# A change to a kernel

A Trainium2 kernel in raw Bass. Each change is traced through the code before it is run; then its result is given, and at the end why.

## The inputs

From the reference program:

~~~python
D_MODEL = 1024
BATCH = 1
SEQ = 1024
DEPTH = 1
CHUNK = 64
HEAD_DIM = 64
RWKV_HEADS = 8
D_RWKV = RWKV_HEADS * HEAD_DIM
SB_HEADS = 8
D_SB = SB_HEADS * HEAD_DIM
DECAY_LORA = 64
AAA_LORA = 64
GATE_LORA = 128
D_FF = 4 * D_MODEL
Q_BLOCK = 128
DEEPNORM_ALPHA = (2.0 * DEPTH) ** 0.25
DEEPNORM_BETA = (8.0 * DEPTH) ** -0.25
LN_EPS = 1e-5
ADALN_EPS = 1e-6
GN_EPS = 64e-5
RW_SIZES = (D_RWKV, D_RWKV, D_RWKV, DECAY_LORA, AAA_LORA, GATE_LORA)
REST_SIZES = (D_SB, D_SB, D_SB, D_MODEL, D_MODEL)
D_SHIFT = sum(RW_SIZES)
D_IN = D_SHIFT + sum(REST_SIZES)
kernel_name = 'rwkv7_stickbreaking_hybrid_deepnorm_adaln'
_drawn_inputs = setup_inputs
def setup_inputs(seed: int = 0) -> dict:
    key = jax.random.key(seed)
    ks = jax.random.split(key, 28)
    nrm = lambda i, shape, s: jax.random.normal(ks[i], shape, jnp.float32) * s
    L = DEPTH
    beta = DEEPNORM_BETA
    col_scale = jnp.concatenate([
        jnp.ones((2 * D_RWKV,), jnp.float32), jnp.full((D_RWKV,), beta, jnp.float32),
        jnp.ones((DECAY_LORA + AAA_LORA + GATE_LORA + 2 * D_SB,), jnp.float32),
        jnp.full((D_SB,), beta, jnp.float32), jnp.ones((2 * D_MODEL,), jnp.float32)])
    return {
        'x': nrm(0, (BATCH, SEQ, D_MODEL), 1.0),
        'c': nrm(1, (BATCH, D_MODEL), 1.0),
        'w_ada': nrm(2, (L, D_MODEL, 6 * D_MODEL), D_MODEL ** -0.5),
        'b_ada': nrm(3, (L, 6 * D_MODEL), 0.02),
        'w_in': nrm(4, (L, D_MODEL, D_IN), D_MODEL ** -0.5) * col_scale,
        'mu_shift': jax.random.uniform(ks[5], (L, D_SHIFT), jnp.float32),
        'rw_w0': jax.random.uniform(ks[6], (L, D_RWKV), jnp.float32, -6.0, 1.0),
        'rw_w2': nrm(7, (L, DECAY_LORA, D_RWKV), 0.1 * DECAY_LORA ** -0.5),
        'rw_a0': nrm(8, (L, D_RWKV), 0.5),
        'rw_a2': nrm(9, (L, AAA_LORA, D_RWKV), 0.5 * AAA_LORA ** -0.5),
        'rw_g2': nrm(10, (L, GATE_LORA, D_RWKV), GATE_LORA ** -0.5),
        'rw_kk': 0.85 + nrm(11, (L, D_RWKV), 0.05),
        'rw_ka': 1.0 + nrm(12, (L, D_RWKV), 0.05),
        'rw_rk': nrm(13, (L, RWKV_HEADS, HEAD_DIM), 0.1),
        'rw_gn_g': 1.0 + nrm(14, (L, D_RWKV), 0.05),
        'rw_gn_b': nrm(15, (L, D_RWKV), 0.02),
        'w_branch_a': nrm(16, (L, D_RWKV, D_MODEL), beta * D_RWKV ** -0.5),
        'w_branch_b': nrm(17, (L, D_SB, D_MODEL), beta * D_SB ** -0.5),
        'w_out': nrm(18, (L, D_MODEL, D_MODEL), beta * D_MODEL ** -0.5),
        'ln1_g': 1.0 + nrm(19, (L, D_MODEL), 0.05),
        'ln1_b': nrm(20, (L, D_MODEL), 0.02),
        'w_ff1': nrm(21, (L, D_MODEL, D_FF), beta * D_MODEL ** -0.5),
        'b_ff1': nrm(22, (L, D_FF), 0.02),
        'w_ff2': nrm(23, (L, D_FF, D_MODEL), beta * D_FF ** -0.5),
        'b_ff2': nrm(24, (L, D_MODEL), 0.02),
        'ln2_g': 1.0 + nrm(25, (L, D_MODEL), 0.05),
        'ln2_b': nrm(26, (L, D_MODEL), 0.02),
    }
def setup_inputs(seed=0):
    import zlib
    import numpy as np
    out = dict(_drawn_inputs(seed))
    spreads = {}
    factors = {'b_ada': 5.811,
     'rw_w2': 8.0,
     'rw_a0': 5.136,
     'rw_a2': 4.366,
     'rw_kk': 5.751,
     'rw_ka': 5.86,
     'rw_rk': 2.719,
     'rw_gn_g': 22.148,
     'rw_gn_b': 61.392,
     'ln1_b': 2.959,
     'b_ff1': 8.0,
     'b_ff2': 5.849,
     'ln2_b': 2.806}
    for name, (base, spread) in spreads.items():
        noise = np.random.default_rng([zlib.crc32(name.encode()), seed]).standard_normal(out[name].shape)
        drawn = base * np.exp(spread * noise) if base else spread * noise
        out[name] = __import__('jax').numpy.asarray(drawn.astype(out[name].dtype))
    for name, factor in factors.items():
        out[name] = (out[name] * factor).astype(out[name].dtype)
    return out
~~~

## The kernel

This version passes the check below. Parts that the changes do not touch are left out, as marked.

~~~python
from contextlib import ExitStack
import numpy as np
import concourse.bass as bass
from concourse import mybir
F32 = mybir.dt.float32
BF16 = mybir.dt.bfloat16
ALU = mybir.AluOpType
ACT = mybir.ActivationFunctionType
ds = bass.ds
P = 128
SEQ = 1024
D = 1024
KT = D // P
TT = SEQ // P
HALF = 512
DR = 512
PAIRS = DR // P
HD = 64
# ... lines 19 to 61 left out
class Turn:
# ... lines 63 to 70 left out
    def after(self):
        if not self.f:
            return Turn(self.p, self.dp, 1, self.n)
        return None if isinstance(self.p, int) and self.p + self.dp == self.n - 1 else Turn(self.p, self.dp + 1, 0, self.n)
# ... lines 75 to 89 left out
def first_weights(nc, tag, buffers, source):
    stage, hi, lo = buffers
    s_in, s_hi, s_lo = ([nc.alloc_semaphore(f"{tag}_first_{n}{u}") for u in range(len(stage))] for n in ("in", "hi", "lo"))
# ... lines 93 to 105 left out
def split_stream(es, nc, tag, count, units, source, w_used, buffers=None):
    stage, hi, lo = buffers or weight_buffers(es, nc, tag, units)
    done = 0 if buffers is None else 1
# ... lines 109 to 119 left out
    def load(sp):
        with sp.Fori(done, count) as i:
            load_step(sp, i)
    st = Net()
    def split_hi(act, i, u):
        act.wait_ge(loaded[u], (i + (1 - done)) * (16 * len(source(u, 0))))
        act.wait_ge(w_used[u], i + 1)
        act.activation(hi[u][:], stage[u][:], ACT.Copy).then_inc(hi_ready[u], 1)
    def cut_lo(pool, i, u):
        pool.wait_ge(hi_ready[u], i + (1 - done))
        pool.tensor_tensor(lo[u][:], stage[u][:], hi[u][:], ALU.subtract).then_inc(lo_ready[u], 1)
    def split_lo(pool, first=True):
        if first:
            credit(pool, st.free)
# ... lines 134 to 136 left out
    st.stage, st.hi, st.lo, st.loaded, st.hi_ready, st.lo_ready = stage, hi, lo, loaded, hi_ready, lo_ready
    st.load_step, st.free = load_step, lo_ready * (1 + done)
    st.load, st.split_hi, st.split_lo, st.cut_lo = load, split_hi, split_lo, cut_lo
    return st
# ... lines 141 to 150 left out
ADA = {n: i * KT for i, n in enumerate(("sh1", "sc1", "g1", "sh2", "sc2", "g2"))}
ADA_PARTS = 6 * D // HALF
CPH = HALF // P
def phase_start(nc, g, a):
    with ExitStack() as es:
        sb = lambda n, s, d=F32: es.enter_context(nc.sbuf_tensor(n, s, d))
        psum = lambda n, w=HALF: es.enter_context(nc.psum_tensor(n, [P, w], F32))
        sem = lambda n: nc.alloc_semaphore(n)
        rows, crows = sb("rows", [P, P]), sb("crows", [KT, P])
        s_in, s_tr, s_zero, s_one, s_cols, s_tab = (sem(f"par_{n}") for n in "in tr zero one cols tab".split())
# ... lines 161 to 165 left out
        s_const = sem("par_const")
# ... lines 167 to 173 left out
        s_wada = [sem(f"ada_in{n}") for n in range(early)]
        s_acc, s_sum = ([sem(f"ada_{n}{u}") for u in range(2)] for n in "acc sum".split())
        s_sig, s_sil, s_step, s_ada, s_wlate, s_late, s_lstep, s_lsum, s_lada = (
            sem(f"ada_{n}") for n in "sig sil step ada wlate late lstep lsum lada".split())
# ... lines 178 to 181 left out
        x = [(g.c_hi, g.c_lo)[t // 4][:].rearrange("p a n -> p (a n)").bitcast(F32)[:, (t % 4) * D:(t % 4 + 1) * D] for t in range(TT)]
        st, mv, rs = sb("st", [P, TT, 2, 6]), sb("mv", [P, TT, 2]), sb("rs", [P, TT, 2])
        hf = [sb(f"hf{u}", [P, HALF]) for u in range(NB)]
        s_x = [sem(f"h_x{t}") for t in range(TT)]
        s_st, s_mv, s_sd, s_rs, s_xn, s_turn, s_hf, s_hi, s_lo0, s_lo1 = (
            sem(f"h_{n}") for n in "st mv sd rs xn turn hf hi lo0 lo1".split())
        pieces = [(kt, h) for k0 in (0, KT // 2) for h in range(2) for kt in range(k0, k0 + KT // 2)]
        NH = len(pieces)
        w_used, s_raw, s_diff, s_shift = ([sem(f"zs_{n}{u}") for u in range(2)] for n in "used raw diff shift".split())
        s_pad = sem("zs_pad")
# ... lines 192 to 200 left out
        def _(sp):
# ... lines 202 to 204 left out
            for t in range(TT):
# ... lines 206 to 228 left out
        def _(pe):
# ... lines 230 to 237 left out
            def turn(n):
                kt, h = pieces[n]
                pe.wait_ge(s_xn, 4 * h + 4)
# ... lines 241 to 280 left out
        def _(act):
            cc = ROWS["c"][0]
            def normalise(t):
                act.wait_ge(s_rs, 2 * t + 2)
                act.activation(x[t], x[t], ACT.Identity, bias=rs[:, t, 1:2], scale=rs[:, t, 0:1]).then_inc(s_xn, 1)
            act.wait_ge(s_const, 16)
            for t in range(TT):
                act.wait_ge(s_mv, t + 1)
                act.activation(rs[:, t, 0:1], mv[:, t, 1:2], ACT.Sqrt, bias=g.misc(2)).then_inc(s_sd, 1)
                if t:
                    normalise(t - 1)
            normalise(TT - 1)
# ... lines 293 to 295 left out
            for n in range(NH):
# ... lines 297 to 302 left out
                act.activation(hf[n % NB][:], h_ps[n % NB], ACT.Identity, bias=g.ada[:, ADA["sh1"] + kt:ADA["sh1"] + kt + 1],
# ... lines 304 to 318 left out
        def _(dve):
# ... lines 320 to 324 left out
            def accumulate(buf, u, step, before, done):
                for kt in range(KT):
                    src, c = wst[buf][:, kt, :], g.csil[:, kt:kt + 1]
                    if kt:
                        dve.wait_ge(step, before + kt)
                        op = dve.scalar_tensor_tensor(acc[u][:], src, c, acc[u][:], ALU.mult, ALU.add)
                    else:
                        op = dve.tensor_scalar(acc[u][:], src, c, None, ALU.mult)
                    op.then_inc(done if kt == KT - 1 else step, 1)
# ... lines 334 to 338 left out
            def finish(n):
# ... lines 340 to 342 left out
                dve.scalar_tensor_tensor(g.ada[:, at:at + CPH], ada_ps[n % 2][:, 0:CPH], one,
                                         g.cols[:, b_at + at:b_at + at + CPH], ALU.add, ALU.add).then_inc(s_ada, 1)
            def normalise(t):
                dve.wait_ge(s_sd, t + 1)
                dve.reciprocal(rs[:, t, 0:1], rs[:, t, 0:1]).then_inc(s_rs, 1)
                dve.wait_ge(s_rs, 2 * t + 1)
                dve.scalar_tensor_tensor(rs[:, t, 1:2], mv[:, t, 0:1], -1.0, rs[:, t, 0:1], ALU.mult, ALU.mult).then_inc(s_rs, 1)
            for t in range(TT):
                dve.wait_ge(s_x[t], 16)
                for h in range(2):
                    dve.bn_stats(st[:, t, h, :], x[t][:, h * HALF:(h + 1) * HALF]).then_inc(s_st, 1)
                dve.wait_ge(s_st, 2 * t + 2)
                dve.bn_aggr(mv[:, t, :], st[:, t, :, :].rearrange("p a b -> p (a b)")).then_inc(s_mv, 1)
                if t:
                    normalise(t - 1)
            normalise(TT - 1)
# ... lines 359 to 362 left out
            dve.tensor_scalar(g.cols[:, at8 + 7:at8 + 8 * PAIRS:8], g.cols[:, ka:at8 + 8 * PAIRS:8], -1.0, 1.0, ALU.mult, ALU.add).then_inc(s_tab, 1)
# ... lines 364 to 386 left out
            with dve.Fori(0, steps) as i:
# ... lines 388 to 390 left out
                for u in range(2):
                    dve.wait_ge(s_raw[u], i + 2)
                    dve.tensor_tensor(diff[u][:], raw[u][:, 0:SEQ], raw[u][:, 1:SEQ + 1], ALU.subtract).then_inc(s_diff[u], 1)
                    if u == 0:
                        dve.wait_ge(s_lsum, i + 1)
                        dve.tensor_tensor(g.ada[:, ds(i * CPH + early * CPH, CPH)], ada_ps[early % 2][:, 0:CPH],
                                          g.cols[:, ds(i * CPH + (b_at + early * CPH), CPH)], ALU.add).then_inc(s_lada, 1)
                    dve.wait_ge(s_diff[u], i + 1)
                    dve.scalar_tensor_tensor(g.z[:, ds(i * 2 + u, 1), :].rearrange("p a n -> p (a n)"), diff[u][:],
                                             g.cols[:, ds(i * 2 + (mu + u), 1)],
                                             raw[u][:, 1:SEQ + 1], ALU.mult, ALU.add).then_inc(s_shift[u], 1)
# ... lines 402 to 404 left out
            dve.tensor_scalar(v, v, 1.0, None, ALU.add).then_inc(s_ada, 1)
# ... lines 406 to 444 left out
def phase_stick(nc, g, a):
    with ExitStack() as es:
        sb = lambda n, s, d=F32: es.enter_context(nc.sbuf_tensor(n, s, d))
        sem = lambda n: nc.alloc_semaphore(n)
        v = values(g)
        qk = [g.z[:, 4 + b, :] for b in range(2)]
        vs = sb("vs", [P, TT, P])
# ... lines 452 to 458 left out
        w_used = [sem(f"sb_used{u}") for u in range(2)]
        s_one, s_qk, s_vs, s_z, s_sig, s_scan, s_att, s_tr, s_pv, s_ohi, s_olo = (
            sem(f"sb_{n}") for n in "one qk vs z sig scan att tr pv ohi olo".split())
        s_tre = [sem(f"sb_tre{b}") for b in range(2)]
        units = [(e, i) for i in range(TT) for e in range(2)]
        NU = len(units)
        LAST = NU - 1
        s_half = sem("sb_half")
# ... lines 467 to 472 left out
        load_next, split_next, cut_next, _ = first_weights(nc, "mg", g.merge_buffers, merge_source(a))
# ... lines 474 to 577 left out
        def _(act):
# ... lines 579 to 607 left out
            def pair(p, first, last):
# ... lines 609 to 616 left out
                for x in (2, 3):
                    half(p, x)
                    if last:
                        split_next(act, x - 2)
                    else:
                        ws.split_hi(act, p + 1, halves[x][0])
                for n in range(LAST):
# ... lines 624 to 626 left out
                    if n == 2 and last:
                        split_next(act, 2)
# ... lines 629 to 668 left out
def phase_recurrence(nc, g, a):
    with ExitStack() as es:
        sb = lambda n, s=(P, HALF), d=F32: es.enter_context(nc.sbuf_tensor(f"rec_{n}", list(s), d))
        sem = lambda n: nc.alloc_semaphore(f"rws_{n}")
        NB, NT, NC = 8, 4, 8
# ... lines 674 to 676 left out
        sg, av, cum, eN, kkr, tmp, k2 = (sb(n) for n in "sg av cum eN kkr tmp k2".split())
# ... lines 678 to 681 left out
        bt, kt_, bh, kh, vt = (sb(n) for n in "bt kt bh kh vt".split())
        bn, kn, vn = (sb(n, (P, NT, P)) for n in "bn kn vn".split())
# ... lines 684 to 686 left out
        X, T, TTr = sb("X", (P, NB, P)), sb("T", (P, NB, P)), sb("TT", (P, NB, P))
        gt, st, sbd = sb("gt", (P, NC, P)), sb("st", (P, NC + 1, HD)), sb("sbd", (P, NC, P))
# ... lines 689 to 692 left out
        names = ("wa gs th zero pc pt lora sg a kkr sq ss rk cum cumE t k2 ssm rt rn kk aN eI eN eE wc AT RT VT BT KT BhT KhT "
                 "M1 M1e pair TT0 M2 M2e nat natE mv mvE T1 T1e X Xe TX T Tt Tte u ue nu wm tw pq Z ze G ge H Yl S0 S sbd ch Y "
                 "vw vhi vlo vmm vout ysb mean yc sqy var sd ri bo bv gm y1 y2 y3 y4 yhi ylo").split()
        s = {n: sem(n) for n in names}
# ... lines 697 to 699 left out
        load_next, split_next, cut_next, _ = first_weights(nc, "sb", qk_buffers(g), qk_source(a))
# ... lines 701 to 709 left out
        def wait(eng, t, name, k=1, j=None):
# ... lines 711 to 730 left out
        def _(pool):
# ... lines 732 to 758 left out
            def turn(t):
                front(t.after(), t)
# ... lines 761 to 767 left out
        def _(act):
            act.activation(th[0:LORA_W, :], th[0:LORA_W, :], ACT.Tanh).then_inc(s["th"], 1)
            act.activation(zgs, zgs, ACT.Sigmoid).then_inc(s["th"], 1)
            def front1(t):
# ... lines 772 to 777 left out
                act.activation(sg[:], F[0][:], ACT.Sigmoid, bias=col(W0)).then_inc(s["sg"], 1)
                wait(act, t, "lora", 2)
                act.activation(av[:], F[1][:], ACT.Sigmoid, bias=col(A0)).then_inc(s["a"], 1)
# ... lines 781 to 797 left out
            def tail1(t):
# ... lines 799 to 801 left out
                for e in range(2):
                    r = slice(HD * e, HD * e + HD)
                    act.activation(sbd[r, :, r], st[r, 0:NC, :], ACT.Copy).then_inc(s["sbd"], 1)
# ... lines 805 to 814 left out
            def tail4(t):
                if t is not None:
                    wait(act, t, "var")
                    act.activation(ysb[:], T0[:], ACT.Sqrt, bias=g.misc(4), scale=1.0 / HD).then_inc(s["sd"], 1)
# ... lines 819 to 827 left out
            def turn(t):
                last, nxt = t.before(), t.after()
# ... lines 830 to 839 left out
                wait(act, t, "mv")
# ... lines 841 to 869 left out
            def epilogue(t):
                for tt in range(TT):
                    if 2 <= tt < 7:
                        (tail1, tail2, tail3, tail4, tail5)[tt - 2](t)
                    if tt >= 6:
                        split_next(act, tt - 6)
# ... lines 876 to 880 left out
        def _(dve):
# ... lines 882 to 892 left out
            def front2(t):
# ... lines 894 to 896 left out
                dve.tensor_tensor_scan(cum[:], g.reset[:], sg[:], 0.0, ALU.mult, ALU.add).then_inc(s["cum"], 1)
                wait(dve, t, "a")
                dve.tensor_scalar(k2[:], av[:], col(KA), col(OMKA), ALU.mult, ALU.add).then_inc(s["t"], 1)
# ... lines 900 to 927 left out
            def chain0(t):
# ... lines 929 to 931 left out
                if t.f:
                    dve.tensor_copy(st[:, 0, :], st[:, NC, :]).then_inc(s["S0"], 1)
                else:
                    dve.memset(st[:, 0, :], 0.0).then_inc(s["S0"], 1)
                wait(dve, t, "S0")
            def chain(t, c):
# ... lines 938 to 940 left out
                dve.scalar_tensor_tensor(st[:, c + 1, :], st[:, c, :], wc[t.f][:, c:c + 1], T0[:, c * HD:(c + 1) * HD],
                                         ALU.mult, ALU.add).then_inc(s["S"], 1)
            def tail1(t):
# ... lines 944 to 949 left out
                dve.scalar_tensor_tensor(yc[:], T0[:], -1.0 / HD, ysb[:], ALU.mult, ALU.add).then_inc(s["yc"], 1)
# ... lines 951 to 955 left out
            def tail3(t):
                if t is None:
                    return
                wait(dve, t, "sd")
# ... lines 960 to 964 left out
                dve.tensor_scalar(yc[:], yc[:], pt[:, 0:1], pt[:, 1:2], ALU.mult, ALU.add).then_inc(s["y2"], 1)
            def tail4(t):
# ... lines 967 to 970 left out
                dve.tensor_tensor(yc[:], yc[:], rk[t.f][:], ALU.add).then_inc(s["y3"], 1)
# ... lines 972 to 976 left out
            def masked(t, x, src, dst, done):
                blk = 4 * (x % 2) + 2 * (x // 2)
                wait(dve, t, src, 4, x + 1)
                dve.tensor_tensor(dst[:, blk:blk + 2, :, :], M[x][:].rearrange("p (j x n) -> p j x n", x=2, n=P), masks, ALU.mult).then_inc(s[done], 1)
            def turn(t):
                last, nxt = t.before(), t.after()
# ... lines 983 to 991 left out
                dve.tensor_tensor(TTr[:], TTr[:], full("ident", NB), ALU.add).then_inc(s["TT0"], 1)
# ... lines 993 to 997 left out
                for lv, size in enumerate(LEVELS):
# ... lines 999 to 1003 left out
                    for h in range(2):
                        wait(dve, t, "TX", 8, 2 * lv + h + 1)
                        dve.tensor_tensor(T[:, 4 * h:4 * h + 4, :], bank(2 - 2 * (lv % 2) + h), T[:, 4 * h:4 * h + 4, :], ALU.add).then_inc(s["T"], 1)
# ... lines 1007 to 1010 left out
                for h in range(2):
                    wait(dve, t, "tw", 2, h + 1)
                    dve.tensor_tensor(PQ[:, 4 * h:4 * h + 4, :], bank(h), U[:, 4 * h:4 * h + 4, :], ALU.add).then_inc(s["pq"], 1)
                front3(nxt)
                wait(dve, t, "Z")
                dve.tensor_tensor(c4(zt), bank(2), ar[t.f][:, :, 1, :], ALU.add).then_inc(s["ze"], 1)
# ... lines 1017 to 1030 left out
        def _(pe):
# ... lines 1032 to 1048 left out
            def chain(t, c):
# ... lines 1050 to 1056 left out
                pe.matmul(T0[:, c * HD:(c + 1) * HD], gt[:, c, :], st[:, c, :], start=False, stop=True, skip_group_check=True).then_inc(s["ch"], 1)
# ... lines 1058 to 1085 left out
            def product(left, right, b0, done):
                def half(h):
                    for b in range(4):
                        last = pe.matmul(M[b0 + h][:, b * P:(b + 1) * P], left(4 * h + b), right(4 * h + b), start=True, stop=True)
                    last.then_inc(s[done], 1)
# ... lines 1091 to 1094 left out
            def turn(t):
                last, nxt = t.before(), t.after()
# ... lines 1097 to 1099 left out
                for left, n, done in ((bt, 0, "M1"), (kt_, 4, "M2")):
                    for x, (jp, e) in enumerate(jobs):
# ... lines 1102 to 1113 left out
                        mm.then_inc(s[done], 1)
# ... lines 1115 to 1134 left out
                mm.then_inc(s["mv"], 1)
# ... lines 1136 to 1184 left out
                wait(pe, last, "sd")
# ... lines 1186 to 1217 left out
            def epilogue(t):
# ... lines 1219 to 1224 left out
                for tt in range(TT):
# ... lines 1226 to 1236 left out
def phase_merge(nc, g, a):
    with ExitStack() as es:
        sb = lambda n, s, d=F32: es.enter_context(nc.sbuf_tensor(f"mg_{n}", s, d))
        sem = lambda n: nc.alloc_semaphore(f"mgs_{n}")
        w_used = [sem(f"used{u}") for u in range(3)]
        s_ya, s_sa, s_sb, s_pa, s_pb, s_m, s_hi, s_lo, s_wout, s_ohi, s_olo = (sem(n) for n in "ya sa sb pa pb m hi lo wout ohi olo".split())
# ... lines 1243 to 1247 left out
        def _(sp):
            ws.load(sp)
            sp.dma_start(g.x1[:], a["w_out"][0].rearrange("(k p) n -> p k n", p=P)).then_inc(s_wout, 16)
        @block.gpsimd
        def _(pool):
# ... lines 1253 to 1261 left out
            for kt in range(EARLY_OUT):
                pool.wait_ge(s_ohi, kt + 1)
                pool.tensor_tensor(g.c_lo[:, kt, :], g.x1[:, kt, :], g.c_hi[:, kt, :], ALU.subtract).then_inc(s_olo, 1)
# ... lines 1265 to 1278 left out
        def _(act):
            credit(act, [s_sa, s_sb])
            def step(i, last):
# ... lines 1282 to 1287 left out
                if last:
                    act.wait_ge(s_ya, KT)
                    act.wait_ge(s_wout, 16)
                    for kt in range(EARLY_OUT):
                        act.activation(g.c_hi[:, kt, :], g.x1[:, kt, :], ACT.Copy).then_inc(s_ohi, 1)
# ... lines 1293 to 1300 left out
        def _(dve):
            credit(dve, [s_pa, s_pb])
            with dve.Fori(0, KT) as i:
# ... lines 1304 to 1312 left out
                dve.tensor_tensor(m[:], ga[:], gb[:], ALU.add).then_inc(s_m, 1)
            dve.wait_ge(s_hi, KT)
            dve.tensor_tensor(g.b_lo[:, KT - 1, :], m[:], g.b_hi[:, KT - 1, :], ALU.subtract).then_inc(s_lo, 1)
def gate_rows(es, nc, g):
    diag = [es.enter_context(nc.sbuf_tensor(f"gr_diag{u}", [P, CPH, P], F32)) for u in range(2)]
    ps = [es.enter_context(nc.psum_tensor(f"gr_ps{u}", [P, HALF], F32)) for u in range(2)]
    s_diag, s_mm, s_row = (nc.alloc_semaphore(f"gr_{n}") for n in "diag mm row".split())
# ... lines 1320 to 1326 left out
                              g.ada[:, at:at + CPH].unsqueeze(2).to_broadcast([P, CPH, P]), ALU.mult).then_inc(s_diag, 1)
    def spread(pe):
        for x in range(len(jobs)):
            pe.wait_ge(s_diag, x + 1)
            if x >= 2:
                pe.wait_ge(s_row, x - 1)
            pe.matmul(ps[x % 2][:], g.ones[:], diag[x % 2][:].rearrange("p a n -> p (a n)"), start=True, stop=True).then_inc(s_mm, 1)
    def store(act):
        for x, (dst, _, h) in enumerate(jobs):
            act.wait_ge(s_mm, x + 1)
            act.activation(dst[:, h * HALF:(h + 1) * HALF], ps[x % 2][:], ACT.Copy).then_inc(s_row, 1)
    return diagonals, spread, store, (s_row, len(jobs))
def ff_half(pe, out, hi, lo, g, h):
    at = slice(h * HALF, (h + 1) * HALF)
    for kt in range(KT):
        for y, (w, act) in enumerate(((hi, g.a_hi), (hi, g.a_lo), (lo, g.a_hi))):
            last = pe.matmul(out[:, at], w[:, kt, :], act[:, kt, at], start=(kt == 0 and y == 0), stop=(kt == KT - 1 and y == 2))
    return last
def phase_out(nc, g, a):
    with ExitStack() as es:
        sb = lambda n, s=(P, D), d=F32: es.enter_context(nc.sbuf_tensor(f"ou_{n}", list(s), d))
        psum = lambda n: es.enter_context(nc.psum_tensor(f"ou_{n}", [P, D], F32))
        names = "seen vec brow mm gm y s1 v1 sd1 r1 n1 gain bias keep s2 v2 sd2 r2 n2 turn hf hi lo whi wlo".split()
        s = {n: nc.alloc_semaphore(f"ous_{n}") for n in names}
        s_x = [nc.alloc_semaphore(f"ous_x{u}") for u in range(2)]
        xt, y, yn = ([sb(f"{n}{u}") for u in range(2)] for n in ("x", "y", "yn"))
        hf = sb("hf", (P, KT, P))
        vec = sb("vec", (P, 3, D))
        st = [sb(f"st{x}", (P, 2, 6)) for x in range(2)]
        mv = [[sb(f"mv{x}{u}", (P, 2)) for u in range(2)] for x in range(2)]
        rs = [[sb(f"rs{x}{u}", (P, 2)) for u in range(2)] for x in range(2)]
        ps, turned = g.ps, psum("turned")
        diagonals, spread, store, (s_row, rows) = gate_rows(es, nc, g)
        block = es.enter_context(nc.Block())
        whi, wlo = g.c_hi, g.c_lo
        w1 = a["w_ff1"][0].rearrange("(k p) n -> p k n", p=P)
        load_next, split_next, cut_next, next_ready = first_weights(nc, "ff1", ff_buffers(g), lambda u, i: [(slice(0, KT), w1[:, :, u * P:(u + 1) * P])])
        row = lambda t: t.p * (2 * P) + (2 * t.dp + t.f) * P
        tok = lambda t: ds(row(t), P)
        tile = lambda t: g.x1[:, ds(t.p * 2 + (2 * t.dp + t.f), 1), :].rearrange("p a n -> p (a n)")
        def wait(eng, t, name, k=1, j=None):
            if t is not None:
                eng.wait_ge(s[name], t.count(k, k if j is None else j))
        def low(eng, t):
            if t is not None:
                wait(eng, t, "hi")
                eng.tensor_tensor(g.a_lo[:, :, tok(t)], hf[:], g.a_hi[:, :, tok(t)], ALU.subtract).then_inc(s["lo"], 1)
        two = lambda t: t and t.before() and t.before().before()
        run = lambda eng, turn, epilogue: turns(eng, TT // 2, lambda t: None, turn, epilogue)
        @block.sync
        def _(sp):
            for v, src in enumerate((a["ln1_g"][0], a["ln1_b"][0], a["b_ff2"][0])):
                sp.dma_start(vec[:, v, :], src.partition_broadcast(P)).then_inc(s["vec"], 16)
            load_next(sp)
            def turn(t):
                wait(sp, two(t), "y", 2)
                sp.dma_start(xt[t.f][:], a["x"][0][tok(t), :]).then_inc(s_x[t.f], 16)
            run(sp, turn, lambda t: None)
        @block.scalar
        def _(act):
            for kt in range(EARLY_OUT, KT):
                act.activation(whi[:, kt, :], g.x1[:, kt, :], ACT.Copy).then_inc(s["whi"], 1)
            store(act)
            def piece(t):
                if t is None:
                    return
                wait(act, t, "turn")
                wait(act, t.before(), "lo")
                for kt in range(KT):
                    act.activation(hf[:, kt, :], turned[:, kt * P:(kt + 1) * P], ACT.Identity,
                                   bias=g.ada[:, ADA["sh2"] + kt:ADA["sh2"] + kt + 1],
                                   scale=g.ada[:, ADA["sc2"] + kt:ADA["sc2"] + kt + 1]).then_inc(s["hf"], 1)
                wait(act, t, "hf", KT)
                act.activation(g.a_hi[:, :, tok(t)], hf[:], ACT.Copy).then_inc(s["hi"], 1)
            def second(t):
                wait(act, t, "r2", 2)
                wait(act, two(t), "turn")
                act.activation(yn[t.f][:], y[t.f][:], ACT.Identity, bias=rs[1][t.f][:, 1:2], scale=rs[1][t.f][:, 0:1]).then_inc(s["n2"], 1)
            def root(t, x):
                wait(act, t, ("v1", "v2")[x])
# ... lines 1407 to 1412 stand in the diff
                if t.after() is None:
# ... lines 1414 to 1422 stand in the diff
        @block.gpsimd
        def _(pool):
            for kt in range(EARLY_OUT, KT, 3):
                pool.wait_ge(s["whi"], kt - EARLY_OUT + 1)
                pool.tensor_tensor(wlo[:, kt, :], g.x1[:, kt, :], whi[:, kt, :], ALU.subtract).then_inc(s["wlo"], 1)
            def turn(t):
                low(pool, two(t))
                if t.after() and not t.after().after():
                    for u in range(2):
                        cut_next(pool, u)
            def epilogue(t):
                low(pool, t.before())
            run(pool, turn, epilogue)
        @block.vector
        def _(dve):
            for kt in range(EARLY_OUT, KT):
                if (kt - EARLY_OUT) % 3:
                    dve.wait_ge(s["whi"], kt - EARLY_OUT + 1)
                    dve.tensor_tensor(wlo[:, kt, :], g.x1[:, kt, :], whi[:, kt, :], ALU.subtract).then_inc(s["wlo"], 1)
            diagonals(dve)
            dve.wait_ge(s_row, rows)
            dve.wait_ge(s["vec"], 48)
            dve.tensor_tensor(vec[:, 2, :], vec[:, 2, :], g.g2, ALU.mult).then_inc(s["brow"], 1)
            def aggregate(t, x):
                wait(dve, t, ("s1", "s2")[x], 2)
                dve.sem_inc(s["seen"], 1)
                dve.bn_aggr(mv[x][t.f][:], st[x][:].rearrange("p a b -> p (a b)")).then_inc(s[("v1", "v2")[x]], 1)
            def scale(t, x):
                r, n = rs[x][t.f], ("r1", "r2")[x]
                wait(dve, t, ("sd1", "sd2")[x])
                dve.reciprocal(r[:, 0:1], r[:, 0:1]).then_inc(s[n], 1)
                wait(dve, t, n, 2, 1)
                dve.scalar_tensor_tensor(r[:, 1:2], mv[x][t.f][:, 0:1], -1.0, r[:, 0:1], ALU.mult, ALU.mult).then_inc(s[n], 1)
            def keep(t):
                if t is not None:
                    dve.scalar_tensor_tensor(tile(t), y[t.f][:], ALPHA, vec[:, 2, :], ALU.mult, ALU.add).then_inc(s["keep"], 1)
            def turn(t):
                wait(dve, two(t), "n2")
                if t.f == 0:
                    dve.wait_ge(s_x[0], (t.p + t.dp) * 16 + 16)
                else:
                    dve.wait_ge(s_x[1], (t.p + t.dp) * 16 + 16)
                for h in range(2):
                    at = slice(h * HALF, (h + 1) * HALF)
                    wait(dve, t, "mm", 2, h + 1)
                    dve.tensor_tensor(y[t.f][:, at], ps[t.f][:, at], g.g1[:, at], ALU.mult).then_inc(s["gm"], 1)
                    wait(dve, t, "gm", 2, h + 1)
                    dve.scalar_tensor_tensor(y[t.f][:, at], xt[t.f][:, at], ALPHA, y[t.f][:, at], ALU.mult, ALU.add).then_inc(s["y"], 1)
                    wait(dve, t, "y", 2, h + 1)
                    dve.sem_inc(s["seen"], 1)
                    dve.bn_stats(st[0][:, h, :], y[t.f][:, at]).then_inc(s["s1"], 1)
                aggregate(t, 0)
                keep(t.before())
                scale(t, 0)
                wait(dve, t, "n1")
                dve.tensor_tensor(y[t.f][:], y[t.f][:], vec[:, 0, :], ALU.mult).then_inc(s["gain"], 1)
                wait(dve, t, "gain")
                dve.tensor_tensor(y[t.f][:], y[t.f][:], vec[:, 1, :], ALU.add).then_inc(s["bias"], 1)
                wait(dve, t, "bias")
                wait(dve, t.before(), "v2")
                dve.sem_inc(s["seen"], 1)
                for h in range(2):
                    dve.bn_stats(st[1][:, h, :], y[t.f][:, h * HALF:(h + 1) * HALF]).then_inc(s["s2"], 1)
                aggregate(t, 1)
                scale(t, 1)
            def epilogue(t):
                keep(t)
                low(dve, t)
            run(dve, turn, epilogue)
        @block.tensor
        def _(pe):
            def rest():
                pe.wait_ge(s["wlo"], KT - EARLY_OUT)
            def turned_tile(t):
                if t is None:
                    return
                wait(pe, t, "n2")
                wait(pe, t.before(), "hf", KT)
                for kt in range(KT):
                    last = pe.transpose(turned[:, kt * P:(kt + 1) * P], yn[t.f][:, kt * P:(kt + 1) * P], g.tile("ident"))
                last.then_inc(s["turn"], 1)
            def turn(t):
                wait(pe, two(t), "gm", 2)
                for h in range(2):
                    gemm_tokens(pe, ps[t.f][:, h * HALF:(h + 1) * HALF], g.b_hi, g.b_lo, tok(t), whi, wlo,
                                slice(h * HALF, (h + 1) * HALF), range(KT), None if t.before() or h else rest).then_inc(s["mm"], 1)
                    if h == 0:
                        if t.before() is None:
                            spread(pe)
                        turned_tile(two(t))
            def epilogue(t):
                pe.wait_ge(s["lo"], TT // 2)
                for u in range(2):
                    next_ready(pe, u)
                    wait(pe, t if u else t.before(), "gm", 2)
                    ff_half(pe, ps[u], ff_buffers(g)[1][u], ff_buffers(g)[2][u], g, 0)
                    turned_tile(t if u else t.before())
            run(pe, turn, epilogue)
def ff_buffers(g):
    tile = lambda at: g.z[:, at, :].rearrange("p (k n) -> p k n", n=P)
    part = lambda at, x: g.z[:, at, x * HALF:(x + 1) * HALF].bitcast(BF16).rearrange("p (k n) -> p k n", n=P)
    return [tile(10 + u) for u in range(2)], [part(12 + u, 0) for u in range(2)], [part(12 + u, 1) for u in range(2)]
def ff_weights(nc, g, a):
    ff = Net()
    w1 = a["w_ff1"][0].rearrange("(k p) n -> p k n", p=P)
    stage, ff.hi, ff.lo = ff_buffers(g)
    loaded, hi_ready, ff.lo_ready, ff.used = ([nc.alloc_semaphore(f"ff1_{n}{u}") for u in range(2)] for n in "in hi lo used".split())
    def load(sp, m, u, col):
        sp.wait_ge(ff.lo_ready[u], m + 1)
        sp.dma_start(stage[u], w1[:, :, ds(col, P)]).then_inc(loaded[u], 16)
    def split_hi(act, m, u):
        act.wait_ge(loaded[u], m * 16)
        act.wait_ge(ff.used[u], m + 1)
        act.activation(ff.hi[u], stage[u], ACT.Copy).then_inc(hi_ready[u], 1)
    def split_lo(pool, m, u):
        pool.wait_ge(hi_ready[u], m)
        pool.tensor_tensor(ff.lo[u], stage[u], ff.hi[u], ALU.subtract).then_inc(ff.lo_ready[u], 1)
    ff.load, ff.split_hi, ff.split_lo = load, split_hi, split_lo
    return ff
def phase_mlp(nc, g, a, out):
    with ExitStack() as es:
        sb = lambda n, s, d=F32: es.enter_context(nc.sbuf_tensor(f"ff_{n}", s, d))
        sem = lambda n: nc.alloc_semaphore(f"ffs_{n}")
        GT = 4
        NGR = DFF // P // GT
        w2 = a["w_ff2"][0].rearrange("(g k p) n -> p (g k) n", p=P, k=GT)
        st2 = sb("st2", [P, GT, D])
        hi2, lo2 = ([sb(f"{n}{b}", [P, GT, D], BF16) for b in range(2)] for n in ("hi2_", "lo2_"))
        r = [sb(f"r{u}", [P, SEQ]) for u in range(2)]
        ps1 = g.ps
        ps2 = [es.enter_context(nc.psum_tensor(f"ff_ps2_{u}", [P, HALF], F32)) for u in range(4)]
        ff = ff_weights(nc, g, a)
        s_used1 = ff.used
        s_relu, s_sq, s_uhi, s_ulo = ([sem(f"{n}{u}") for u in range(2)] for n in "relu sq uhi ulo".split())
        s_l2, s_m2, s_h2, s_o2, s_mm2, s_acc = (sem(n) for n in "l2 m2 h2 o2 mm2 acc".split())
# ... lines 1558 to 1564 stand in the diff
            with eng.Fori(0, (NGR - 2) // 2) as r_:
                for par in range(2):
                    step(r_ * 2 + par, par, False)
            step(NGR - 2, 0, False)
            step(NGR - 1, 1, True)
        @block.sync
        def _(sp):
            def group(gr, first):
                for t in range(first, GT):
                    ff.load(sp, gr * 2 + t // 2, t % 2, gr * (GT * P) + t * P)
                sp.wait_ge(s_o2, gr * GT + 1)
                sp.dma_start(st2[:], w2[:, ds(gr * GT, GT), :]).then_inc(s_l2, 16)
            group(0, 2)
            with sp.Fori(1, NGR) as gr:
                group(gr, 0)
# ... lines 1580 to 1586 stand in the diff
        def _(act):
            b1 = ROWS["bff1"][0]
            def group(gr, par, last):
                for t in range(GT):
                    u, m = t % 2, gr * 2 + t // 2
                    act.wait_ge(s_used1[u], m + 2)
                    act.wait_ge(s_ulo[u], m + 1)
                    act.activation(r[u][:], ps1[u][:], ACT.Relu, bias=g.cols[:, ds(gr * GT + (b1 + t), 1)]).then_inc(s_relu[u], 1)
                    if not (last and t >= 2):
                        ff.split_hi(act, m + 1, u)
                    act.wait_ge(s_sq[u], m + 1)
                    act.activation(g.c_hi[:, GT * par + t, :], r[u][:], ACT.Copy).then_inc(s_uhi[u], 1)
            def split2(gr, par):
                act.wait_ge(s_m2, gr * GT + GT)
                for k in range(GT):
                    act.activation(hi2[par][:, k, :], st2[:, k, :], ACT.Copy).then_inc(s_h2, 1)
            def first():
                group(0, 0, False)
                split2(0, 0)
            def step(i, par, last):
                if not last:
                    group(i + 1, 1 - par, isinstance(i, int))
                    act.wait_ge(s_mm2, i * NO + 1)
                    split2(i + 1, 1 - par)
            credit(act, s_relu)
            steps(act, first, step)
            for t in range(TT):
                act.wait_ge(s_mv, t + 1)
                act.activation(rs[:, t, 0:1], mv[:, t, 1:2], ACT.Sqrt, bias=g.misc(3)).then_inc(s_sd, 1)
                act.wait_ge(s_rs, 2 * t + 2)
                act.activation(g.x1[:, t, :], g.x1[:, t, :], ACT.Identity, bias=rs[:, t, 1:2], scale=rs[:, t, 0:1]).then_inc(s_xn, 1)
        @block.gpsimd
        def _(pool):
            credit(pool, ff.lo_ready * 2 + s_ulo + [s_o2])
            def group(gr, par, last):
                for t in range(GT):
                    u, m = t % 2, gr * 2 + t // 2
                    if not (last and t >= 2):
                        ff.split_lo(pool, m + 1, u)
                    pool.wait_ge(s_uhi[u], m + 1)
                    pool.tensor_tensor(g.c_lo[:, GT * par + t, :], r[u][:], g.c_hi[:, GT * par + t, :], ALU.subtract).then_inc(s_ulo[u], 1)
            def split2(gr, par):
                for k in range(GT):
                    pool.wait_ge(s_h2, gr * GT + k + 1)
                    pool.tensor_tensor(lo2[par][:, k, :], st2[:, k, :], hi2[par][:, k, :], ALU.subtract).then_inc(s_o2, 1)
            def first():
                group(0, 0, False)
                split2(0, 0)
            def step(i, par, last):
                if not last:
# ... lines 1637 to 1652 stand in the diff
                    gain(t - 1)
                dve.wait_ge(s_sd, t + 1)
                dve.reciprocal(rs[:, t, 0:1], rs[:, t, 0:1]).then_inc(s_rs, 1)
                dve.wait_ge(s_rs, 2 * t + 1)
                dve.scalar_tensor_tensor(rs[:, t, 1:2], mv[:, t, 0:1], -1.0, rs[:, t, 0:1], ALU.mult, ALU.mult).then_inc(s_rs, 1)
            def gain(t):
                dve.wait_ge(s_vec, 32)
                dve.wait_ge(s_xn, t + 1)
                dve.tensor_tensor(g.x1[:, t, :], g.x1[:, t, :], vec[:, 0, :], ALU.mult).then_inc(s_gain, 1)
            def scale2(gr):
                dve.wait_ge(s_l2, gr * 16 + 16)
                for k in range(GT):
                    dve.tensor_tensor(st2[:, k, :], st2[:, k, :], g.g2, ALU.mult).then_inc(s_m2, 1)
            def group(gr):
                for t in range(GT):
                    u, m = t % 2, gr * 2 + t // 2
                    dve.wait_ge(s_relu[u], m + 2)
                    dve.tensor_tensor(r[u][:], r[u][:], r[u][:], ALU.mult).then_inc(s_sq[u], 1)
            def first():
                scale2(0)
                group(0)
            def step(i, par, last):
                if not last:
                    scale2(i + 1)
                    group(i + 1)
                for x in range(NO):
                    t, h = x // 2, x % 2
# ... lines 1680 to 1689 stand in the diff
            credit(pe, [s_mm2] + s_used1)
            def group(gr, begun=0):
                for t in range(GT):
                    u, m = t % 2, gr * 2 + t // 2
                    if t < begun:
                        ff_half(pe, ps1[u], ff.hi[u], ff.lo[u], g, 1).then_inc(s_used1[u], 1)
                        continue
                    pe.wait_ge(ff.lo_ready[u], m + 2)
                    pe.wait_ge(s_relu[u], m + 1)
                    gemm_rows(pe, ps1[u], ff.hi[u], ff.lo[u], g.a_hi, g.a_lo, range(KT), range(KT)).then_inc(s_used1[u], 1)
            def second(i, par):
                pe.wait_ge(s_o2, i * GT + GT + 1)
                for u in range(2):
                    pe.wait_ge(s_ulo[u], i * 2 + 3)
                for x in range(NO):
                    t, h = x // 2, x % 2
                    pe.wait_ge(s_acc, i * NO + (x - 3 if x > 3 else 0) + 1)
                    gemm_tokens(pe, ps2[x % 4][:], g.c_hi, g.c_lo, slice(t * P, (t + 1) * P), hi2[par], lo2[par],
                                slice(h * HALF, (h + 1) * HALF), range(GT * par, GT * par + GT)).then_inc(s_mm2, 1)
            def step(i, par, last):
                if not last:
                    group(i + 1)
                second(i, par)
            steps(pe, lambda: group(0, 2), step)
def setup(nc, es):
    g = Net()
    sb = lambda n, s, d=F32: es.enter_context(nc.sbuf_tensor(n, s, d))
    g.const = sb("const", [P, len(CT), P])
    g.tile = lambda n: g.const[:, CT[n], :]
    g.misc = lambda n: g.const[:, CT["misc"], n:n + 1]
    g.reset = sb("reset", [P, HALF])
    g.cols = sb("cols", [P, P + KT])
    g.idb = sb("idb", [P, P], BF16)
    g.negb = sb("negb", [P, P], BF16)
    g.ada = sb("ada", [P, 6 * KT])
    g.csil = sb("csil", [P, KT])
    g.ones = sb("ones", [P, P])
    g.a_hi = sb("a_hi", [P, KT, SEQ], BF16)
    g.a_lo = sb("a_lo", [P, KT, SEQ], BF16)
    g.c_hi = sb("c_hi", [P, KT, SEQ], BF16)
    g.c_lo = sb("c_lo", [P, KT, SEQ], BF16)
    return g
def build(nc, a, out):
    with ExitStack() as es:
        g = setup(nc, es)
        g.z = es.enter_context(nc.sbuf_tensor("z", [P, NSH, SEQ], F32))
        g.x1, g.g1, g.g2 = g.z[:, 0:TT, :], g.z[:, TT, :], g.z[:, TT + 1, :]
        with nc.cleanup_on_exit():
            phase_start(nc, g, a)
        with nc.cleanup_on_exit():
            phase_recurrence(nc, g, a)
        with ExitStack() as both:
            g.b_hi, g.b_lo = (both.enter_context(nc.sbuf_tensor(n, [P, KT, SEQ], BF16)) for n in ("b_hi", "b_lo"))
            with ExitStack() as merge:
                g.merge_buffers = weight_buffers(merge, nc, "mg", 3)
                with nc.cleanup_on_exit():
                    phase_stick(nc, g, a)
                with nc.cleanup_on_exit():
                    phase_merge(nc, g, a)
            g.ps = [es.enter_context(nc.psum_tensor(f"tokens_ps{u}", [P, D], F32)) for u in range(2)]
            with nc.cleanup_on_exit():
                phase_out(nc, g, a)
        with nc.cleanup_on_exit():
            phase_mlp(nc, g, a, out[0])
_INS = ["x", "c", "w_ada", "b_ada", "w_in", "mu_shift", "rw_w0", "rw_w2", "rw_a0", "rw_a2", "rw_g2", "rw_kk", "rw_ka", "rw_rk",
        "rw_gn_g", "rw_gn_b", "w_branch_a", "w_branch_b", "w_out", "ln1_g", "ln1_b", "w_ff1", "b_ff1", "w_ff2", "b_ff2",
        "ln2_g", "ln2_b"]
def kernel(**inputs):
    import concourse.bacc as bacc
    from concourse.bass_utils import run_bass_kernel_spmd
    nc = bacc.Bacc("TRN2", target_bir_lowering=False, num_devices=1)
    tiles, reset = constants()
    arrays = {n: np.ascontiguousarray(inputs[n]) for n in _INS} | {"const_tiles": tiles, "const_reset": reset}
    aps = {n: nc.dram_tensor(n, v.shape, mybir.dt.from_np(v.dtype), kind="ExternalInput").ap() for n, v in arrays.items()}
    out = nc.dram_tensor("out", [1, SEQ, D], F32, kind="ExternalOutput").ap()
    build(nc, aps, out)
    r = run_bass_kernel_spmd(nc, [arrays], core_ids=[0])
    return r.results[0]["out"]
~~~

## The check

Each version is built for the chip and then run in the instruction-level simulator with its race detector on. The run must end, and the outputs must be finite and agree with the reference within bounds. A version can fail by a data race, a semaphore race, a deadlock, NaN or inf, wrong values, a read of memory that it has not written, or a refusal by the build. The simulator fills memory that was never written with NaN and refuses most reads of bytes that still belong to an earlier tile. The race detector takes semaphore waits and drains, with what follows from them, as order. Queue order serves between TensorE's matmuls and transposes, except in the row-tile case below; on another engine it does not order a compute instruction's write after an earlier compute instruction's read, whatever the distance. It also counts as data races, when nothing orders them, two engines on one PSUM bank and 32-partition quadrant, reads included; two matmuls from different row tiles of one tiling mode into one bank and quadrant; and two Pool instructions in which different Q7 cores both read or both write the same 16 partitions, the cores being counted from each operand's start partition. A wait on an engine's compute instruction covers its earlier compute instructions. Most reads of SBUF or PSUM bytes last written under another tensor's name are refused, padding included.

## Change 1, to the kernel above

~~~diff
--- before.py
+++ after.py
@@ -1407,6 +1407,9 @@
                 act.activation(rs[x][t.f][:, 0:1], mv[x][t.f][:, 1:2], ACT.Sqrt, bias=g.misc((3, 2)[x])).then_inc(s[("sd1", "sd2")[x]], 1)
             def turn(t):
                 piece(two(t))
+                if t.after() and not t.after().after():
+                    for u in range(2):
+                        split_next(act, u)
                 root(t, 0)
                 wait(act, t, "r1", 2)
                 act.activation(y[t.f][:], y[t.f][:], ACT.Identity, bias=rs[0][t.f][:, 1:2], scale=rs[0][t.f][:, 0:1]).then_inc(s["n1"], 1)
@@ -1414,9 +1417,6 @@
                     piece(t.before())
                 root(t, 1)
                 second(t)
-                if t.after() and not t.after().after():
-                    for u in range(2):
-                        split_next(act, u)
             def epilogue(t):
                 piece(t)
             run(act, turn, epilogue)
@@ -1558,7 +1558,7 @@
         NO = 2 * TT
         vec = sb("vec", [P, 2, D])
         st, mv, rs = sb("st", [P, TT, 2, 6]), sb("mv", [P, TT, 2]), sb("rs", [P, TT, 2])
-        s_vec, s_st, s_mv, s_sd, s_rs, s_xn, s_gain, s_bias, s_out = (sem(n) for n in "vec st mv sd rs xn gain bias out".split())
+        s_vec, s_st, s_mv, s_sd, s_rs, s_xn, s_gain, s_bias, s_last, s_out = (sem(n) for n in "vec st mv sd rs xn gain bias last out".split())
         block = es.enter_context(nc.Block())
         def steps(eng, first, step):
             first()
@@ -1580,7 +1580,10 @@
             for x, v in enumerate((a["ln2_g"][0], a["ln2_b"][0])):
                 sp.dma_start(vec[:, x, :], v.partition_broadcast(P)).then_inc(s_vec, 16)
             for t in range(TT):
-                sp.wait_ge(s_bias, t + 1)
+                if t < TT - 1:
+                    sp.wait_ge(s_bias, t + 1)
+                else:
+                    sp.wait_ge(s_last, 1)
                 sp.dma_start(out[t * P:(t + 1) * P, :], g.x1[:, t, :]).then_inc(s_out, 16)
             sp.wait_ge(s_out, 16 * TT)
         @block.scalar
@@ -1637,16 +1640,17 @@
                     group(i + 1, 1 - par, isinstance(i, int))
                     split2(i + 1, 1 - par)
             steps(pool, first, step)
-            for t in range(TT):
+            for t in range(TT - 1):
                 pool.wait_ge(s_gain, t + 1)
                 pool.tensor_tensor(g.x1[:, t, :], g.x1[:, t, :], vec[:, 1, :], ALU.add).then_inc(s_bias, 1)
         @block.vector
         def _(dve):
             credit(dve, [s_acc])
-            def norm(t, done):
+            def norm(t, h, done):
                 dve.wait_ge(s_acc, done)
-                for h in range(2):
-                    dve.bn_stats(st[:, t, h, :], g.x1[:, t, h * HALF:(h + 1) * HALF]).then_inc(s_st, 1)
+                dve.bn_stats(st[:, t, h, :], g.x1[:, t, h * HALF:(h + 1) * HALF]).then_inc(s_st, 1)
+                if h == 0:
+                    return
                 dve.wait_ge(s_st, 2 * t + 2)
                 dve.bn_aggr(mv[:, t, :], st[:, t, :, :].rearrange("p a b -> p (a b)")).then_inc(s_mv, 1)
                 if t:
@@ -1680,10 +1684,12 @@
                     dve.wait_ge(s_mm2, i * NO + x + 2)
                     acc = g.x1[:, t, h * HALF:(h + 1) * HALF]
                     dve.tensor_tensor(acc, ps2[x % 4][:], acc, ALU.add).then_inc(s_acc, 1)
-                    if last and h:
-                        norm(t, i * NO + x + 2)
+                    if last:
+                        norm(t, h, i * NO + x + 2)
                 if last:
                     gain(TT - 1)
+                    dve.wait_ge(s_gain, TT)
+                    dve.tensor_tensor(g.x1[:, TT - 1, :], g.x1[:, TT - 1, :], vec[:, 1, :], ALU.add).then_inc(s_last, 1)
             steps(dve, first, step)
         @block.tensor
         def _(pe):
~~~

### Trace

1. The hunks in order.
 - (a) `phase_out`, ACT `turn`: the two `split_next(act, u)` calls move from after `second(t)` to between `piece(two(t))` and `root(t, 0)`. They touch the `ff_buffers` stage (`g.z` rows 10, 11) and hi halves (rows 12, 13).
 - (b) `phase_mlp`: new semaphore `s_last`.
 - (c) SP output loop: tile 7 waits on `s_last` instead of `s_bias`.
 - (d) Pool bias loop: 7 trips instead of 8.
 - (e) DVE `norm(t, h, done)`: one half of `bn_stats` per call, returning early for h = 0.
 - (f) DVE `step`: `norm` is called for every x of the last step; after `gain(TT - 1)` come a wait on `s_gain` and the bias add on `g.x1[:, 7, :]`.

2. Hunk (a), condition. `t.after() and not t.after().after()` holds for the second-last turn only, t = 6, before and after. Pool's `cut_next` uses the same condition and is untouched. Each split still runs once per u, so the counts of the split's semaphores do not move.

3. Hunk (a): can the earlier split block ACT? Its body is left out, but its only input is the stage, filled by `load_next(sp)`. SP issues that before any turn, ahead of every `xt` load. Those loads therefore cannot sit behind ACT work of turn 6. ACT reaches `root(6, 0)` after the split; DVE's turn 6 waits `sd1`, which merely comes later. No increment the load needs comes from the calls the split now precedes, as far as the printed lines show.

4. Hunk (a): does the earlier write hit live bytes? In this phase `g.x1` is rows 0 to 7, `g.g1` row 8, `g.g2` row 9; `tile(t)` stays within rows 0 to 7. Rows 12 and 13 are named only by `ff_buffers`. Their readers are Pool's cut and PE's `ff_half`, both after the split through `cut_next` and `next_ready`. An earlier write inside the same turn meets no other reader.

5. Hunk (a): waits that go with the move. A wait on the split used to cover ACT's `root(6, ·)`, `n1` and `second(6)` too. Who could have leaned on that? Pool, through `cut_next`, and PE, through `next_ready`.
 - Pool afterwards runs `low(pool, t.before())` in its epilogue, with its own `wait(eng, t, "hi")` before reading `hf` and `a_hi`.
 - PE's `turned_tile` has `wait(pe, t, "n2")` for `yn` and `wait(pe, t.before(), "hf", KT)` for the `turned` banks.
 - `ff_half` into `ps[u]` has the `gm` wait for DVE's read of that PSUM, and `pe.wait_ge(s["lo"], TT // 2)` for tiles 0 to 3 of `a_hi` and `a_lo`.
 Every one of these names its own producer, so nothing hung on the lost coverage. DVE never waits on the split.

6. Hunk (a): ACT neighbours. `piece(two(t))` ahead writes `hf` and `a_hi`; `root` behind writes `rs`. The split reads rows 10 and 11 and writes rows 12 and 13, disjoint from both.

7. Hunk (b). Ten targets, `s_vec s_st s_mv s_sd s_rs s_xn s_gain s_bias s_last s_out`, against ten names `vec st mv sd rs xn gain bias last out`: the order matches. The name `ffs_last` repeats no other name of the phase. The printed lists of this phase come to some thirty semaphores, with 256 per core stated by the Trainium skill's page on the architecture. How `cleanup_on_exit` returns earlier ones is not printed, and one extra is small next to the recurrence's list.

8. Hunks (c) and (d), counts. Pool increments `s_bias` for t = 0..6, reaching 7. SP waits 1..7 for t = 0..6, then `s_last >= 1`. The largest value waited for on `s_bias` equals the largest reached. SP's final `s_out` wait is 16 * 8 = 128 with eight DMAs of 16, so it still ends.

9. Hunk (e), the acc value. `credit(dve, [s_acc])` supplies the 1 that the counts presuppose: PE's first wait is `i * NO + 0 + 1` = 1 at i = 0. After the add of x in step i the value is i * 16 + x + 2. In the last step i = 7: x = 0 gives 114, and `norm(0, 0, 114)` waits for exactly that add. x = 1 gives 115 for half 1; x = 15 gives 129. So each `bn_stats` reads its own half after that half's add has completed, though both run on DVE. Only DVE increments `s_acc`.

10. Hunk (e), the stats. For t = 0: h = 0 writes `st[:, 0, 0, :]`, `s_st` 1; h = 1 writes `st[:, 0, 1, :]`, `s_st` 2; then the wait for 2t + 2 = 2 and `bn_aggr`. For t = 3 the count is 8, for t = 7 it is 16. Does the add for half 1 collide with the half-0 stats? The columns are 512:1024 against 0:512, disjoint. ACT overwrites `x1[:, t]` only after `s_rs >= 2t + 2`, which follows `bn_aggr` and so the `s_st` wait covering both reads.

11. Hunk (e), possible cycle. The new h = 0 wait is on DVE's own previous instruction, already issued. PE at x = 4 waits `i * NO + 2`, met by the add of x = 0, before any norm wait on ACT. `norm(t, 1)` still waits `s_xn >= t` through `gain(t - 1)` and `s_sd >= t + 1`. ACT supplies these in order: sqrt t, then normalise t, the latter on `s_rs` from DVE's scaling. At t = 1, `gain(0)` needs `s_xn` 1, which needs `s_rs` 2, issued in `norm(0, 1)`. The chain runs forward.

12. Hunk (f). `gain(6)` runs inside `norm(7, 1)`, then `gain(7)` waits `s_xn >= 8` and brings `s_gain` to 8. The new wait for TT = 8 is met by it alone, so the in-place add reads a finished product. `vec[:, 1, :]` is loaded: `gain` waited `s_vec >= 32`, both DMAs in full. The operands are fp32 SBUF from partition 0, legal for a DVE `tensor_tensor`, both inputs in one quadrant, as the Trainium skill's VectorE page asks.

13. Hunk (f), other parties on tile 7. Pool no longer touches row 7 and only reads `vec[:, 1, :]`, a read shared with DVE. ACT's write of row 7 precedes `s_xn` 8. SP reads it after `s_last`. Pool's waits reach `s_gain` 7, supplied before DVE's final gain, and the tile gets the bias once, as before.

14. Weighing. The arithmetic of all eight tiles is unchanged, every count is reached, and each new wait has an earlier increment. The riskiest new access is the half-0 `bn_stats` straight after its add, closed by `dve.wait_ge(s_acc, done)` with done = i * 16 + x + 2; next is the DVE bias add, closed by `dve.wait_ge(s_gain, TT)`. The forecast is a pass, with residual doubt on the unprinted body of `split_next`.

Verdict before the run: it passes the check (chance of passing: 94 in 100).

### Result

The version passed the check.

## Why change 1 passed

A near version failed with a semaphore race:

~~~text
SemaphoreRace: DVE (I-9681) increments semaphore 129:ffs_bias from 7 to 8 and is not ordered after SP (I-8838)'s wait for it >= 1, which can be met by Pool (I-9283) (incremented it to 1) and also by this update: on hardware the wait may pass after either.
~~~

From that version to this one:

~~~diff
--- before.py
+++ after.py
@@ -1559,5 +1559,5 @@
         vec = sb("vec", [P, 2, D])
         st, mv, rs = sb("st", [P, TT, 2, 6]), sb("mv", [P, TT, 2]), sb("rs", [P, TT, 2])
-        s_vec, s_st, s_mv, s_sd, s_rs, s_xn, s_gain, s_bias, s_out = (sem(n) for n in "vec st mv sd rs xn gain bias out".split())
+        s_vec, s_st, s_mv, s_sd, s_rs, s_xn, s_gain, s_bias, s_last, s_out = (sem(n) for n in "vec st mv sd rs xn gain bias last out".split())
         block = es.enter_context(nc.Block())
         def steps(eng, first, step):
@@ -1581,5 +1581,8 @@
                 sp.dma_start(vec[:, x, :], v.partition_broadcast(P)).then_inc(s_vec, 16)
             for t in range(TT):
-                sp.wait_ge(s_bias, t + 1)
+                if t < TT - 1:
+                    sp.wait_ge(s_bias, t + 1)
+                else:
+                    sp.wait_ge(s_last, 1)
                 sp.dma_start(out[t * P:(t + 1) * P, :], g.x1[:, t, :]).then_inc(s_out, 16)
             sp.wait_ge(s_out, 16 * TT)
@@ -1687,5 +1690,5 @@
                     gain(TT - 1)
                     dve.wait_ge(s_gain, TT)
-                    dve.tensor_tensor(g.x1[:, TT - 1, :], g.x1[:, TT - 1, :], vec[:, 1, :], ALU.add).then_inc(s_bias, 1)
+                    dve.tensor_tensor(g.x1[:, TT - 1, :], g.x1[:, TT - 1, :], vec[:, 1, :], ALU.add).then_inc(s_last, 1)
             steps(dve, first, step)
         @block.tensor
~~~

The easiest place to break was the hand-over of tile 7's bias add from Pool to DVE, because SP must learn of it from a second engine. The near version let DVE's add increment `s_bias` as well. Its message says that DVE (I-9681) takes `ffs_bias` from 7 to 8, unordered after SP (I-8838)'s wait for `>= 1`, which Pool (I-9283) or this update can meet.

The rule is the message's: a wait must not be open to an increment that it did not count and that is ordered neither after the wait nor after the increments that it counted. The code shows why the order is missing. DVE's add waits only for `dve.wait_ge(s_gain, TT)`, and DVE itself raises `s_gain`. Nothing there waits for Pool's adds or for SP. DVE could therefore supply the first count while Pool still owes tile 0, and SP would store a tile without its bias. The message says only that on hardware the wait may pass after either; the code does not show that early store to be likely, and it was not run on a chip.

The passing version ends DVE's add with `.then_inc(s_last, 1)`, and SP takes tile 7 on `sp.wait_ge(s_last, 1)`. Pool alone raises `s_bias`, to 7 under `for t in range(TT - 1)`, and SP waits on it for 1 to 7. `s_last` has one increment and one wait, so each wait has a single source.

The trace in hindsight. The forecast was right. Steps 8, 12 and 13 carry it for tile 7: `s_bias` reaches 7, `s_gain` reaches 8 before the add, and SP reads row 7 after `s_last`. The recount agrees: after the add of x the value of `s_acc` is i * 16 + x + 2, so 114, 115 and 129 for i = 7, and `s_out` ends at 128.

The gap is that step 8 names Pool's increments of `s_bias` but then compares totals only. It does not ask whether another engine could increment it too, the point of having `s_last`, and step 14 ranks other accesses as riskiest. In the near version the totals also matched, at 8.

Steps 3 and 14 rested on a left-out body; the pass settles that doubt for the simulator only.

To carry over. When the last trip of a loop moves to another engine, check that its completion does not increment the semaphore that the remaining trips count on, unless it is ordered after their increments or after the waits for them, or every wait on that semaphore is for the total that counts it too. Matching totals do not show this; list who can meet each wait, the earliest included.
